# A change to a kernel

A Trainium2 kernel in raw Bass. Each change is traced through the code before it is run; then its result is given, and at the end why.

## The inputs

From the reference program:

~~~python
D_MODEL = 1024
BATCH = 1
SEQ = 512
DEPTH = 1
GRID_W = 64
CTX_LEN = 256
RET_HEADS = 4
RET_DK = 128
RET_DV = 128
RET_CHUNK = 128
WIN_HEADS = 8
WIN_KV_HEADS = 2
WIN_HEAD_DIM = 64
WINDOW = 128
WIN_BLOCK = 128
NA_HEADS = 8
NA_HEAD_DIM = 64
NA_ROWS_MAX = 8
NA_COLS = 16
N_EXPERTS = 16
EXPERT_HIDDEN = 1024
CAPACITY_FACTOR = 2
N_BRANCHES = 3
N_MOD = 6
ROPE_BASE = 10000.0
EPS = 1e-6
NEG_INF = -1e30
RET_QK = RET_HEADS * RET_DK
RET_V = RET_HEADS * RET_DV
WIN_Q = WIN_HEADS * WIN_HEAD_DIM
WIN_KV = WIN_KV_HEADS * WIN_HEAD_DIM
NA_W = NA_HEADS * NA_HEAD_DIM
IN_SPLITS = (('q_r', RET_QK), ('k_r', RET_QK), ('v_r', RET_V), ('g_r', RET_V),
             ('q_w', WIN_Q), ('k_w', WIN_KV), ('v_w', WIN_KV),
             ('q_n', NA_W), ('k_n', NA_W), ('v_n', NA_W),
             ('gates', N_BRANCHES * D_MODEL))
IN_COLS = 2 * RET_QK + 2 * RET_V + WIN_Q + 2 * WIN_KV + 3 * NA_W + N_BRANCHES * D_MODEL
KV_NAMES = ('k_r', 'v_r', 'k_w', 'v_w', 'k_n', 'v_n')
def setup_inputs(seed=0):
    out = dict(first_inputs(seed))
    for name, value in second_inputs(seed + 1).items():
        if name != "x":
            out[name + "_2"] = value
    return out
def setup_inputs(seed=0):
    import zlib
    import numpy as np
    out = dict(_drawn_inputs(seed))
    spreads = {}
    factors = {'b_mod': 2.985,
     'g_mix': 7.649,
     'g_ffn': 7.759,
     'ret_gn': 8.0,
     'win_sink': 8.0,
     'na_rpb': 8.0,
     'mla_q_norm_2': 8.0,
     'mla_kv_norm_2': 6.026,
     'gla_af_b_2': 5.416,
     'gla_ab_b_2': 5.725,
     'pool_scale_2': 4.481,
     'gla_af_w2_2': 3.973,
     'gla_ab_w2_2': 3.941,
     'gla_norm_2': 4.794}
    for name, (base, spread) in spreads.items():
        noise = np.random.default_rng([zlib.crc32(name.encode()), seed]).standard_normal(out[name].shape)
        drawn = base * np.exp(spread * noise) if base else spread * noise
        out[name] = jnp.asarray(drawn.astype(out[name].dtype))
    for name, factor in factors.items():
        out[name] = (out[name] * factor).astype(out[name].dtype)
    return out
~~~

## The kernel

This version passes the check below. Parts that the changes do not touch are left out, as marked.

~~~python
import concourse.bass as bass
from concourse import mybir
from contextlib import ExitStack
import numpy as np
P = 128
D = 1024
KT = D // P
CTX, SEQ = 256, 512
TOK = CTX + SEQ
TT = TOK // P
EPS = 1e-6
NE, CAP, FF = 16, 64, 1024
# ... lines 13 to 19 left out
ALL = ((0, 384), (384, 384))
# ... lines 21 to 24 left out
B2 = dict(q=0, kv=256, kr=384, mgate=416, px=928, pgate=1440, gq=1952, gk=2208, gv=2464, af=2976,
# ... lines 26 to 28 left out
OWN_CHUNKS = (range(TT), range(2, TT))
# ... lines 30 to 32 left out
def stream_plan():
    def cols(w, lead, name, c0, n):
        return [((name, t), w, lead, None, np.arange(c0 + t * P, c0 + t * P + P)) for t in range(n)]
    def rhs(w, lead, name, c0, n, per=2):
# ... lines 37 to 41 left out
    def mod2(l, b):
        return rhs("mod_w_2", (l,), (("mod2", l), b), b * D, D, per=1)
# ... lines 44 to 55 left out
    for f in range(0, KT, 2):
        for b, w, rows in ((0, "w_ret", None), (1, "w_win", win_rows), (2, "w_na", None)):
            for g in (f, f + 1):
                c0 = B1["gates"] + b * D + g * P
# ... lines 60 to 64 left out
        for kind in ("exp_gate", "exp_up", "exp_down"):
            both = [rhs("w_" + kind, (0, 2 * j + e), (kind, j, e), 0, FF, per=1) for e in (0, 1)]
            out += [tile for k in range(KT) for tile in (both[0][k], both[1][k])]
    for l in LAYERS:
        w = "w_in_2"
        out += cols(w, (l,), ("gq", l), B2["gq"], 2) + cols(w, (l,), ("gk", l), B2["gk"], 2)
        out += rhs(w, (l,), ("gv", l), B2["gv"], 512)
        small = np.full(P, -1)
        small[0:16] = B2["af"] + np.arange(16)
        small[32:48] = B2["ab"] + np.arange(16)
# ... lines 75 to 99 stand in the diff
def is_split(name):
# ... lines 101 to 103 left out
def is_modulation(name):
    kind = name[0] if isinstance(name[0], tuple) else (name[0],)
# ... lines 106 to 128 left out
def constants():
# ... lines 130 to 175 left out
        "t_count": np.broadcast_to(inv_count.reshape(1, -1), (P, 4 * TOK)).astype(f),
# ... lines 177 to 182 stand in the diff
    n = np.arange(P)
# ... lines 184 to 194 left out
def program(nc, dram, scratch, out):
# ... lines 196 to 212 left out
    with ExitStack() as ctx:
# ... lines 214 to 217 left out
        Hhi, Hlo = (ctx.enter_context(nc.sbuf_tensor(n, [P, KT * TOK], f32r))[:, :].rearrange("p (k t) -> p k t", k=KT)
# ... lines 219 to 228 left out
        with nc.sbuf_tensor("arena", [P, ARENA], f32) as arena:
# ... lines 230 to 234 left out
        def sem(name):
            if name not in sems:
                sems[name] = ctx.enter_context(nc.semaphore(name))
            return sems[name]
# ... lines 239 to 246 left out
        psum_full = sem("psum_full")
        group_no = {}
        def cols(*name):
            g = group_no[name]
            return psum[:, (g % 3) * 1024:(g % 3) * 1024 + 1024]
# ... lines 252 to 254 left out
        def Pm(name):
            a, b = PCOL[name]
            return par[:, a:b]
        def area(at, n):
            assert at + n <= ARENA, (at, n, ARENA)
            return arena[:, at:at + n]
        def split(ap, **kw):
            (k, v), = kw.items()
            return ap.rearrange(f"p ({k} n) -> p {k} n", **kw)
        def bank_view(ps, chunks):
            if chunks is ALL:
                return split(ps, a=2)[:, :, 0:384]
            return ps[:, 0:SEQ]
        def tok_view(ap, chunks):
            if chunks is ALL:
                return split(ap, a=2)
            return ap[:, CTX:TOK]
# ... lines 272 to 277 left out
        cond2 = split(small[:, 136:152], a=KT)
# ... lines 279 to 296 left out
        var = small[:, 436:460]
        rstd = small[:, 460:484]
# ... lines 299 to 305 left out
            def next(self, name, n=1):
                self.seen[name] = self.seen.get(name, 0) + n
                return sem(name), self.at(self.seen[name], name)
            def upto(self, name, total):
                self.seen[name] = max(total, self.seen.get(name, 0))
                return sem(name), self.at(total, name)
            def sig(self, name, n=1):
                self.made[name] = self.made.get(name, 0) + n
                self.last = (sem(name), self.made[name], name)
                return sem(name), n
            def read(self, *name):
                g = group_no[name]
                self.last = (psum_free[g % 3], g // 3 + 1, "slot")
                return psum_free[g % 3], 1
            def own(self):
                s, v, key = self.last
                return s, self.at(v, key)
            def written(self, *name):
                return psum_full, self.at(group_no[name] + 1, "groups")
            def taken(self, *name):
                g = group_no[name]
                return psum_free[g % 3], self.at(g // 3 + 1, "slot")
# ... lines 328 to 366 left out
        MRG = 9216
        mSG = split(area(MRG, 4 * TOK), a=4)
# ... lines 369 to 374 left out
        def branch_low(key, b, t, whole=arena_parts):
# ... lines 376 to 392 left out
        def gate_slot(f, b, g):
            return (3 * f + 2 * b + g - f) % 4
# ... lines 395 to 423 left out
        YG, YM, YP = (split(area(i * 3072, 3072), a=4) for i in range(3))
        G = 3072
# ... lines 426 to 432 left out
        gKT = area(G + 17152, 3072)
        def gChunk(i):
            at = G + 13056 + 4096 * i
            return (split(area(at, 512), a=4), split(area(at + 512, 512), a=4),
# ... lines 437 to 445 stand in the diff
        MW = M + 15360
        mCos, mSin = area(MW, 512), area(MW + 512, 512)
        mRaw = split(area(G + 21760, 2 * TOK), a=2)
# ... lines 449 to 461 stand in the diff
        pair_base = {n: sum(4 * len(ATT[m]) for m in PASSES[:i]) for i, n in enumerate(PASSES)}
# ... lines 463 to 476 left out
        def _(pe):
# ... lines 478 to 524 left out
            def project_tile(tile, name, chunks, first=False, src=(Hhi, Hlo), ready="hidden_ready"):
                hi, lo = weight_parts(*tile)
                ps = group(*name)
                for k in range(KT):
                    if first:
                        pe.wait_ge(*E.next(ready))
                    for n, (w, h) in enumerate(part_products(split(hi, a=KT), split(lo, a=KT), src)):
                        for ci, (c0, cn) in enumerate(chunks):
                            ins = mm(ps[:, ci * 512:ci * 512 + cn], w[:, k, :], h[:, k, c0:c0 + cn],
                                     k == 0 and n == 0, k == KT - 1 and n == 2)
                            if k == 0 and n == 0 and ci == 0:
                                refill(ins)
                ins.then_inc(psum_full, 1)
                split_reader.append((psum_full, state["g"]))
                done()
# ... lines 540 to 561 left out
            def modulation_sums(name, b, c):
                ps = group(name, "row", b)
                if state["owed"] and (name, b) != ("mod1", 1):
                    refill(mm(ps[0:2, 512:513], C("ident")[:, 0:2], C("ident")[:, 0:1], True, True))
                for k in range(KT):
                    w = weights((name, b), k)
                    for g in range(4):
                        ins = mm(ps[32 * g:32 * g + 2, 0:256], c[:, k, :], w[:, g * 256:(g + 1) * 256],
                                 k == 0, k == KT - 1)
                        if g == 0:
                            refill(ins)
                    done()
                ins.then_inc(psum_full, 1)
# ... lines 575 to 582 left out
            def token_sums(name, srcs, tiles):
                ps = group("stat", name)
                for i, src in enumerate(srcs):
                    for t in tiles:
                        at = i * TT + t
                        ins = mm(ps[:, at:at + 1], src[:, t * P:(t + 1) * P], C("ones")[:, 0:1], True, True)
                ins.then_inc(psum_full, 1)
            def spread(name, col, tiles):
                ps = group("rstd", name)
                for t in tiles:
                    ins = mm(ps[:, t * P:(t + 1) * P], rstd[:, col + t:col + t + 1].to_broadcast([P, P]),
                             C("ident"), True, True)
                ins.then_inc(psum_full, 1)
# ... lines 596 to 672 left out
            def merge(key, chunks, ys, tags, src0=0):
# ... lines 674 to 680 stand in the diff
                                project(("branch", key, b, g), w[:, :, i * P:(i + 1) * P], ys[b], 4, chunks,
                                        src0=src0)
                            done()
                            continue
# ... lines 685 to 985 left out
            for l in LAYERS:
# ... lines 987 to 996 left out
                for d in range(2):
                    for t in range(2):
                        ps = group("decay", l, d, t)
                        for ci, (c0, n) in enumerate(ALL):
                            ins = mm(ps[:, ci * 512:ci * 512 + n], w2[32 * d:32 * d + 16, t * P:(t + 1) * P],
# ... lines 1002 to 1013 stand in the diff
# ... lines 1014 to 1020 left out
# ... lines 1021 to 1026 stand in the diff
                    for cp in range(3):
# ... lines 1028 to 1039 left out
                for c in OWN_CHUNKS[l]:
# ... lines 1041 to 1043 left out
                    for d in range(2):
                        for t in range(2):
                            for s in range(4):
                                at = ((2 * d + t) * 4 + s) * 64
# ... lines 1048 to 1053 stand in the diff
                        hp = 64 * (h % 2)
                        terms = [(gV[:, c, h * P:(h + 1) * P], gAT[:, h * P:(h + 1) * P])]
                        for d in range(2):
                            if c != SCAN[d][0]:
                                terms.append((gS[hp:hp + 64, d, c, h // 2, :],
                                              QI[hp:hp + 64, 2 * d + h // 2, :]))
                        for n, (a, b) in enumerate(terms):
# ... lines 1061 to 1084 stand in the diff
                    done()
                w = weights("ukv", l)
                kv1 = mKV.rearrange("p (a n) -> p a n", a=1)
                for h in range(8):
                    project(("uk", l, h), w[:, h * 64:(h + 1) * 64].rearrange("p (a n) -> p a n", a=1),
                            kv1, 1, ALL, M=64)
# ... lines 1091 to 1112 left out
                mla_value = lambda t, hh, kt: mV[:, kt, (2 * t + hh) * 64:(2 * t + hh) * 64 + 64]
# ... lines 1114 to 1124 stand in the diff
                    ps = group("mixed", l, g)
                    for ci, (c0, n) in enumerate(own):
                        ins = mm(ps[:, ci * 512:ci * 512 + n], w[:, g, :], pO[:, g, c0:c0 + n], True, True)
# ... lines 1128 to 1136 left out
        def _(act):
# ... lines 1138 to 1151 left out
            def root(name, pick):
                act.wait_ge(*E.own())
                act_(tick[:, 7:8], C("eps"), ACT.Sqrt)
                act.wait_ge(*E.taken("stat", name))
                act_(pick(rstd), pick(var), ACT.Sqrt).then_inc(*E.sig("std_ready"))
            def pick_tokens(c0, n):
                return lambda a: a[:, c0:c0 + n]
            def pick_heads(t0, t1):
                return lambda a: split(a, h=4)[:, :, t0:t1]
            ahead_of = dict(owed=0, passed=0)
            def high():
                i = E.made.get("high_written", 0)
                if i in after_modulation[ahead_of["passed"]:]:
                    ahead_of["owed"] += 1
                    return
                n = split_tiles[i]
                act.wait_ge(*arrived(n))
                if i >= 2:
                    act.wait_ge(*split_reader[i - 2])
                act_(parts[:, i % 2, 0, :], tile_at(n), ACT.Copy).then_inc(*E.sig("high_written"))
            def high_again():
                ahead_of["passed"] += 1
                owed, ahead_of["owed"] = ahead_of["owed"], 0
                for _ in range(owed):
                    high()
            def modulation_rows(name, b):
                act.wait_ge(*E.written(name, "row", b))
                ps = cols(name, "row", b)
                for g in range(4):
                    ins = act_(modRow[name, b][0:2, g * 256:(g + 1) * 256], ps[32 * g:32 * g + 2, 0:256], ACT.Copy)
                ins.then_inc(*E.read(name, "row", b))
# ... lines 1183 to 1199 left out
            def evac(name, dst, chunks=None, n=None, func=ACT.Copy, rows=(0, P), ahead=False, **kw):
                if ahead:
                    high()
                act.wait_ge(*E.written(*name))
                ps = cols(*name)[rows[0]:rows[1], :]
                src = ps[:, 0:n] if chunks is None else bank_view(ps, chunks)
                act_(dst, src, func, **kw).then_inc(*E.read(*name))
            def attention(name, pw, y, col0, sink=False, before=None):
                pP, pT = pw
                us = units(ATT[name])
                nq, base = len(ATT[name]), pair_base[name]
                def exps(i):
                    t, hh, qi = us[i]
                    L, _ = spans(name, qi)
# ... lines 1214 to 1235 left out
                for i in range(len(us)):
# ... lines 1237 to 1240 left out
                    if i % 2:
# ... lines 1242 to 1244 left out
                        if base + i // 2 > 1:
                            act.wait_ge(*E.upto("outputs_done", base + i // 2 - 1))
                        act_(pT[:, i % 4, 0:n], ps[:, 0:n], ACT.Copy).then_inc(*E.read("T", name, i))
                collect(3)
            def gates(key, chunks):
                base = E.seen.get("merged_ready", 0)
                if key != 0:
                    act.wait_ge(*E.next("branches_ready", 4))
                for b in parted(key):
                    for t in range(4):
                        act_(branch_high(key, b, t), branch_whole(key, b, t), ACT.Copy)\
                            .then_inc(*E.sig("branch_high"))
# ... lines 1257 to 1262 stand in the diff
                            evac(("gate", key, b, g), tok_view(mSG[:, gate_slot(f, b, g), :], chunks),
                                 chunks, func=ACT.Sigmoid)
                        if b in parted(key):
                            high()
                act.wait_ge(*E.upto("merged_ready", base + KT))
# ... lines 1268 to 1271 left out
            act_(cond.rearrange("p a b -> p (a b)"), Pm("cond"), ACT.Silu).then_inc(*E.sig("cond_ready"))
            act_(cond2.rearrange("p a b -> p (a b)"), Pm("cond2"), ACT.Silu).then_inc(*E.sig("cond2_ready"))
            act_(lt1, Pm("decay"), ACT.Abs).then_inc(*E.sig("act_step"))
            act.wait_ge(*E.own())
            act_(lt2, lt1, ACT.Exp, scale=-1.0).then_inc(*E.sig("act_step"))
# ... lines 1277 to 1410 left out
            for l in LAYERS:
                own = ALL if l == 0 else IMG
                view = (lambda a: a) if l == 0 else img
# ... lines 1414 to 1429 left out
                for d in range(2):
                    for t in range(2):
# ... lines 1432 to 1434 left out
                        act_(tok_view(gT1[:, 2 * d + t, :], ALL), bank_view(ps, ALL), ACT.Abs, bias=bias)\
                            .then_inc(*E.sig("decay_abs"))
                flat = gT1.rearrange("p a n -> p (a n)")
                act.wait_ge(*E.next("decay_abs", 4))
# ... lines 1439 to 1462 stand in the diff
                    act_(QS, QS, ACT.Exp, scale=1.0 / 16)
                    ks = KS.rearrange("p d t s n -> p (d t s n)")
                    act_(ks, ks, ACT.Exp, scale=1.0 / 16)
                    act_(QI, gB[:, :, c * P:(c + 1) * P], ACT.Exp, scale=1.0 / 16)\
                        .then_inc(*E.sig("chunk_decays"))
                chunk_exps(OWN_CHUNKS[l][0])
# ... lines 1469 to 1507 stand in the diff
                act.wait_ge(*E.own())
# ... lines 1509 to 1519 stand in the diff
                    if g >= 2:
                        act.wait_ge(*E.upto("pooled", base + g - 1))
                    high()
                    act.wait_ge(*E.written("px", l, g))
                    ps = cols("px", l, g)
                    x0 = (g % 2) * (TOK + 32)
                    if l == 0:
                        act_(pX[:, x0 + 8:x0 + 8 + CTX], ps[:, 0:CTX], ACT.Copy)
                        act_(pX[:, x0 + 280:x0 + 408], ps[:, CTX:384], ACT.Copy)
# ... lines 1529 to 1535 stand in the diff
                    evac(("out", ("l", l), f), tok_view(mOUT[:, f, :], own), own, ahead=f < KT - 2)
                    act.wait_ge(*E.taken("out", ("l", l), f))
                    square(mOUT, f, view)
                root(("post", l), pick_tokens(*((0, TT) if l == 0 else (2, 4))))
        @block.vector
        def _(dve):
            E = Eng(dve, "dve")
            V = nc.vector
            stt, tt_, ts_ = V.scalar_tensor_tensor, V.tensor_tensor, V.tensor_scalar
            def add_square(k, view=lambda a: a):
                dve.wait_ge(*E.next("squares_ready", 1 if k > 1 else 2))
                dve.wait_ge(*E.own())
                tt_(view(nRs), view(nRs), view(nSq[:, (k - 1) % 3, :]), ALU.add).then_inc(*E.sig("squares_added"))
# ... lines 1549 to 1551 left out
            def inverse(c0, n):
                dve.wait_ge(*E.next("std_ready"))
# ... lines 1554 to 1570 left out
            def scale_and_part(name, gain):
                dve.wait_ge(*E.written("rstd", name))
                ps = cols("rstd", name)
                def low(k):
                    dve.wait_ge(*E.next("hidden_high"))
                    tt_(Hlo[:, k, :], H3[:, k, :], Hhi[:, k, :], ALU.subtract).then_inc(*E.sig("hidden_ready"))
# ... lines 1577 to 1600 left out
            def attention(name, pw, y, col0, sink=False):
                pP, pT = pw
                us = units(ATT[name])
                nq, base = len(ATT[name]), pair_base[name]
                def maxes(i):
                    t, hh, qi = us[i]
                    L, _ = spans(name, qi)
# ... lines 1608 to 1623 left out
                def invert(t):
                    c0, n = (t % 2) * 8, 2 * nq
# ... lines 1626 to 1784 left out
            V.tensor_copy(wKb[64:128, :], wK[64:128, :]).then_inc(*E.sig("dve_step"))
# ... lines 1786 to 1850 left out
            V.tensor_tensor_scan(eC[0:NE, :], eA[0:NE, :], eM[0:NE, :], 0.0, ALU.mult, ALU.add).then_inc(*E.sig("dve_step"))
# ... lines 1852 to 1943 left out
            for l in LAYERS:
# ... lines 1945 to 1979 left out
                chunks = lambda a: a.rearrange("p a (c n) -> p (a c) n", n=P)
# ... lines 1981 to 2011 left out
                def chunk_exponents(c):
                    QI, QS, KS, _ = gChunk(c % 2)
# ... lines 2014 to 2044 left out
                for i in range(2):
                    V.memset(gChunk(i)[3].rearrange("p a s b n -> p (a s b n)"), 0.0).then_inc(*E.sig("dve_step"))
                dve.wait_ge(*E.taken("gq", l, 1))
                chunk_exponents(OWN_CHUNKS[l][0])
                for c in OWN_CHUNKS[l]:
# ... lines 2050 to 2062 left out
                                      .to_broadcast([P, 4, 2, 32]), ALU.mult)
# ... lines 2064 to 2086 stand in the diff
                dve.wait_ge(*E.next("pool_stage_done"))
                q0, qn = (0, TT) if l == 0 else (2, 4)
                dve.wait_ge(*E.written("stat", ("qn", l)))
                ps = cols("stat", ("qn", l))
                v = var[:, q0:q0 + qn]
                V.tensor_copy(v, ps[:, q0:q0 + qn]).then_inc(*E.sig("dve_step"))
                dve.wait_ge(*E.own())
                tt_(v, v, ps[:, TT + q0:TT + q0 + qn], ALU.add).then_inc(*E.read("stat", ("qn", l)))
                dve.wait_ge(*E.taken("stat", ("qn", l)))
                ts_(v, v, 1.0 / 256, EPS, ALU.mult, ALU.add).then_inc(*E.sig("rank_variances"))
                dve.wait_ge(*E.written("stat", ("kvn", l)))
                ps = cols("stat", ("kvn", l))
                ts_(var[:, TT:2 * TT], ps[:, 0:TT], 1.0 / 128, EPS, ALU.mult, ALU.add)\
                    .then_inc(*E.read("stat", ("kvn", l)))
                inverse(q0, TT + qn)
                dve.wait_ge(*E.written("rstd", ("qn", l)))
                ps = cols("rstd", ("qn", l))
                for t in range(2):
                    dve.wait_ge(*E.taken("mq", l, t))
                    x = view(mRaw[:, t, :])
# ... lines 2107 to 2117 stand in the diff
                    V.tensor_copy(tok_view(mK[0:64, h, :], ALL), bank_view(ps[0:64, :], ALL)).then_inc(*E.read("uk", l, h))
# ... lines 2119 to 2130 left out
                V.memset(tick[:, 1:2], 0.0).then_inc(*E.sig("dve_stage_done"))
# ... lines 2132 to 2142 stand in the diff
                    stt(y, bank_view(ps, own), Pm("pscale" + L)[:, g:g + 1], y, ALU.mult, ALU.mult).then_inc(*E.read("mixed", l, g))
                dve.wait_ge(*E.taken("mixed", l, 3))
                V.tensor_copy(tick[:, 5:6], YP[:, 3, TOK - 1:TOK]).then_inc(*E.sig("branches_ready", 4))
# ... lines 2146 to 2148 left out
                dve.wait_ge(*E.written("rstd", ("post", l)))
# ... lines 2150 to 2158 left out
        def _(pool):
# ... lines 2160 to 2165 left out
            def low(n=1):
                for _ in range(n):
                    i = E.made.get("tile_split", 0)
                    t = split_tiles[i]
                    pool.wait_ge(*E.next("high_written"))
                    G_.tensor_tensor(parts[:, i % 2, 1, :], tile_at(t), parts[:, i % 2, 0, :],
                                     ALU.subtract).then_inc(*E.sig("tile_split"))
# ... lines 2173 to 2197 left out
            pool.wait_ge(*E.written("gate", 0, 2, KT - 1))
            pool.dma_start(R3[:, :, CTX:TOK], dram["acts"][:, :, CTX:TOK]).then_inc(sem("residual_reloaded"), 16)
            pool.dma_start(R3[:, :, 0:CTX], dram["ctx2"]).then_inc(sem("ctx2_loaded"), 16)
# ... lines 2201 to 2205 left out
            pool.dma_start(eWR, dram["router"]).then_inc(sem("router_loaded"), 16)
            for l in LAYERS:
                if l == 0:
                    pool.wait_ge(*E.next("ctx2_loaded", 16))
                    pool.wait_ge(*E.next("residual_ready", 3 * KT))
# ... lines 2211 to 2223 stand in the diff
                pool.wait_ge(*E.next("dve_stage_done"))
                pool.dma_start(pCnt, dram["t_count"]).then_inc(sem("counts_loaded"), 16)
# ... lines 2226 to 2230 left out
                        ins = G_.memset(pX[:, b * (TOK + 32) + 8:b * (TOK + 32) + 264], 0.0)
# ... lines 2232 to 2241 stand in the diff
                    for n in range(g + 1):
                        o = pS[:, (n % 2) * w:(n % 2 + 1) * w]
# ... lines 2244 to 2246 left out
                        G_.tensor_tensor(o[:, new:w - new], a[:, new - s1:w - new - s1],
                                                a[:, new + s2:w - new + s2], ALU.add).then_inc(*E.sig("pool_step"))
# ... lines 2249 to 2256 left out
                    for x0, c0, n in segs:
# ... lines 2258 to 2264 stand in the diff
                pool.dma_start(R3, scratch).then_inc(sem("residual_reloaded"), 16)
                low(6)
                pool.wait_ge(sem("residual_reloaded"), 16 * (l + 2))
# ... lines 2268 to 2273 left out
        def _(sp):
            def load(u, s, used=None):
                if used is not None:
                    sp.wait_ge(sem("weights_used"), used)
                sp.dma_start(slot(s), dram["weights"][u, :, :]).then_inc(loaded[s], 16)
# ... lines 2279 to 2311 left out
    for i, (name, w, lead, rows, cols) in enumerate(plan):
# ... lines 2313 to 2350 left out
def kernel(**inputs):
# ... lines 2352 to 2365 left out
    nc = bacc.Bacc("TRN2", target_bir_lowering=False, num_devices=1)
# ... lines 2367 to 2372 stand in the diff
    got = run_bass_kernel_spmd(nc, [arrays], core_ids=[0]).results[0]["out_x"]
    return got.transpose(1, 0, 2).reshape(D, SEQ).T.reshape(1, SEQ, D)
~~~

## The check

Each version is built for the chip and then run in the instruction-level simulator with its race detector on. The run must end, and the outputs must be finite and agree with the reference within bounds. A version can fail by a data race, a semaphore race, a deadlock, NaN or inf, wrong values, a read of memory that it has not written, or a refusal by the build. The simulator fills memory that was never written with NaN and refuses most reads of bytes that still belong to an earlier tile.

## Change 1, to the kernel above

~~~diff
--- before.py
+++ after.py
@@ -75,25 +75,29 @@
         small[64:96] = B2["kr"] + np.arange(32)
         out.append((("small", l), w, (l,), None, small))
         out.append((("decay_w2", l), None, (l,), None, None))
+        fill = cols(w, (l,), ("mkv", l), B2["kv"], 1) + cols(w, (l,), ("ggate", l), B2["ggate"], 4)
+        fill += cols(w, (l,), ("mgate", l), B2["mgate"], 4)
+        for g in range(4):
+            fill += cols(w, (l,), ("pgate", l, g), B2["pgate"] + g * P, 1)
         mq = cols(w, (l,), ("mq", l), B2["q"], 2)
         if l == 0:
-            mq = mod2(1, 0) + mq[:1] + mod2(1, 1) + mq[1:] + mod2(1, 2)
-        out += mq + cols(w, (l,), ("ggate", l), B2["ggate"], 4)
-        out += cols(w, (l,), ("mkv", l), B2["kv"], 1)
+            out += mod2(1, 0) + fill[0:2] + mod2(1, 1) + fill[2:3] + mod2(1, 2) + fill[3:12]
+        else:
+            out += fill[0:12]
+        out += mq + fill[12:]
         for h in (0, 4):
             out.append((("uq", l, h), "mla_w_uq_2", (l,), None, np.arange(h * 96, h * 96 + 384)))
         ukv = np.arange(8)[:, None] * 128 + np.arange(64)[None, :]
         out.append((("ukv", l), "mla_w_ukv_2", (l,), None, np.r_[ukv.ravel(), ukv.ravel() + 64]))
-        out += cols(w, (l,), ("mgate", l), B2["mgate"], 4)
         for g in range(4):
             out += cols(w, (l,), ("px", l, g), B2["px"] + g * P, 1)
-            out += cols(w, (l,), ("pgate", l, g), B2["pgate"] + g * P, 1)
-        out.append((("pool_w", l), None, (l,), None, None))
         for f in range(0, KT, 2):
             for b, wb in ((0, "w_branch_mla_2"), (1, "w_branch_pool_2"), (2, "w_branch_gla_2")):
                 for g in (f, f + 1):
                     c0 = B2["merge"] + b * D + g * P
                     out.append((("gate", l, b, g), w, (l,), None, np.arange(c0, c0 + P)))
+                if (f, b) == (0, 0):
+                    out.append((("pool_w", l), None, (l,), None, None))
                 out.append((("branch", l, b, f), wb, (l,), None, np.arange(f * P, f * P + 2 * P)))
         out += cols("w_out_2", (l,), ("w_out", l), 0, KT)
     return out
@@ -177,6 +181,15 @@
     }
 GRID_ROWS, GRID_COLS = 8, 64
 IMG_CHUNKS = ((0, CTX), (CTX, SEQ))
+FILLERS = 13
+FILL_DECAYS = (6, 8)
+FILL_STATES = 2
+KEY_DECAYS_AT = (2, 6)
+def filler(l, i):
+    if i == 0:
+        return ("mkv", l), 0
+    kind, t = (("ggate", l), ("mgate", l))[(i - 1) // 4] if i < 9 else None, (i - 1) % 4
+    return (kind, t) if i < 9 else (("pgate", l, t), 0)
 COL_TILES = {5: np.r_[56:64, 0:8], 2: np.arange(8, 24), 3: np.arange(24, 40), 4: np.arange(40, 56)}
 COL_PAIRS = ((5, 2), (2, 3), (3, 4), (4, 5))
 def column_bias(rpb):
@@ -437,9 +450,8 @@
                     area(at + 1024, 2048).rearrange("p (d t s n) -> p d t s n", d=2, t=2, s=4),
                     area(at + 3072, 1024).rearrange("p (a s b n) -> p a s b n", a=4, s=4, b=2))
         gAT = area(G + 21248, 512)
-        gSq = split(area(G + 13056, 3072), a=4)
-        gRs = split(area(G + 17152, 3072), a=4)
-        SILU = split(area(G + 20224, 2 * TOK), a=2)
+        gSq = split(area(12288, 3072), a=4)
+        gGate = split(area(15360, 3072), a=4)
         M = 6144
         mQ, mK = split(area(M, 6144), a=8), split(area(M + 6144, 6144), a=8)
         mV = split(area(M + 12288, 3072), a=TT)
@@ -449,13 +461,14 @@
         mKV = area(MW + 1024 + 2 * TOK, TOK)
         mKR = area(3072, TOK)
         mTp = area(3072 + TOK, TOK)
-        mSil = split(area(23040, 2 * TOK), a=2)
+        mGate = split(area(21632, 3072), a=4)
+        lastFill = area(22528, TOK)
         mSq = split(area(9216, 3 * TOK), a=3)
-        PB = 9216
+        PB = 12288
         pX = area(PB, 2 * (TOK + 32))
-        pCnt = split(area(PB + 4096, 4 * TOK), a=4)
-        pS = area(PB + 8192, 2 * (TOK + 32))
-        pO = split(area(PB + 10240, 4 * TOK), a=4)
+        pCnt = split(area(PB + 1600, 4 * TOK), a=4)
+        pS = area(PB + 4672, 2 * (TOK + 32))
+        pO = split(area(PB + 6272, 4 * TOK), a=4)
         def units(qts):
             return [(t, hh, qi) for t in range(4) for qi in range(len(qts)) for hh in range(2)]
         ATT = {n: range(2) if n[0] == "mlac" else range(4) for n in PASSES}
@@ -674,7 +687,8 @@
                 for f in range(0, KT, 2):
                     for b in range(3):
                         for g in (f, f + 1):
-                            project_tile(("gate", *tags, b, g), ("gate", key, b, g), chunks)
+                            if key == 0 or (f, b) != (0, 0):
+                                project_tile(("gate", *tags, b, g), ("gate", key, b, g), chunks)
                         if b not in parted(key):
                             w = split(weights("branch", *tags, b, f), a=4)
                             for i, g in enumerate((f, f + 1)):
@@ -1002,12 +1016,15 @@
                                      gSM[32 * d:32 * d + 16, c0:c0 + n], True, True)
                         ins.then_inc(psum_full, 1)
                 done()
-                for t in range(2):
-                    if l == 0:
-                        modulation_sums(("mod2", 1), t, cond2)
+                def fill(i):
+                    name = filler(l, i)
+                    project_tile(name, ("fill", l, i), ALL if i == 0 else own)
+                def query(t):
                     project_tile((("mq", l), t), ("mq", l, t), own)
-                if l == 0:
-                    modulation_sums(("mod2", 1), 2, cond2)
+                for i in range(FILL_DECAYS[l]):
+                    if l == 0 and i in (0, 2, 3):
+                        modulation_sums(("mod2", 1), (0, 2, 3).index(i), cond2)
+                    fill(i)
                 pe.wait_ge(*E.next("decayed_keys", 2))
                 for d in range(2):
                     for cp in range(3):
@@ -1021,6 +1038,8 @@
                 if l == 0:
                     for b in range(3):
                         modulation_turn(("mod2", 1), b)
+                for i in range(FILL_DECAYS[l], FILL_DECAYS[l] + FILL_STATES):
+                    fill(i)
                 for p in range(TT // 2):
                     pe.wait_ge(*E.taken("gv", l, p))
                 for d in range(2):
@@ -1048,6 +1067,10 @@
                                 ins = mm(ps[:, at:at + 64], KS[:, d, t, s, :],
                                          QZ[:, 2 * d + t, s, :, :].rearrange("p b n -> p (b n)"), True, True)
                     ins.then_inc(psum_full, 1)
+                    if c < TT - 2:
+                        fill(FILLERS - 1 - (TT - 2) + c)
+                    else:
+                        query(c - (TT - 2))
                     pe.wait_ge(*E.next("chunk_weights"))
                     ps = group("Y", l, c)
                     for h in range(4):
@@ -1061,24 +1084,22 @@
                             at = (h % 2) * 512 + (h // 2) * P
                             ins = mm(ps[:, at:at + P], a, b, n == 0, n == len(terms) - 1)
                     ins.then_inc(psum_full, 1)
-                pe.wait_ge(*E.next("head_squares", 4))
-                token_sums(("gla", l), [gSq[:, h, :] for h in range(4)], OWN_CHUNKS[l])
-                project_tile((("ggate", l), 0), ("ggate", l, 0), own)
-                pe.wait_ge(*E.next("rstd_ready"))
-                for h in range(4):
-                    spread(("gla", l, h), h * TT, OWN_CHUNKS[l])
-                for t in range(1, 4):
-                    project_tile((("ggate", l), t), ("ggate", l, t), own)
-                project_tile((("mkv", l), 0), ("mkv", l), ALL)
                 pe.wait_ge(*E.next("head_squares", 2))
                 token_sums(("qn", l), [mSq[:, 0, :], mSq[:, 1, :]], OWN_CHUNKS[l])
                 pe.wait_ge(*E.next("head_squares"))
                 token_sums(("kvn", l), [mSq[:, 2, :]], range(TT))
+                fill(FILLERS - 1)
                 pe.wait_ge(*E.next("rstd_ready"))
                 spread(("qn", l), 0, OWN_CHUNKS[l])
                 spread(("kvn", l), TT, range(TT))
+                pe.wait_ge(*E.next("head_squares", 4))
+                token_sums(("gla", l), [gSq[:, h, :] for h in range(4)], OWN_CHUNKS[l])
                 pe.wait_ge(*E.next("rank_norms", 3))
                 for hb in (0, 4):
+                    if hb:
+                        pe.wait_ge(*E.next("rstd_ready"))
+                        for h in range(4):
+                            spread(("gla", l, h), h * TT, OWN_CHUNKS[l])
                     w = weights("uq", l, hb)[:, 0:768].rearrange("p (a n) -> p a n", a=2)
                     for h in range(hb, hb + 4):
                         project(("uq", l, h), w[:, :, (h - hb) * 96:(h - hb + 1) * 96], mRaw, 2, own, M=96)
@@ -1114,11 +1135,10 @@
                 attention(("mla", l), mla_score(CTX, True), mla_value, attn_area(MW))
                 if l == 0:
                     attention(("mlac", 0), mla_score(0, False), mla_value, attn_area(MW))
-                for t in range(4):
-                    project_tile((("mgate", l), t), ("mgate", l, t), own)
                 for g in range(4):
                     project_tile((("px", l, g), 0), ("px", l, g), own)
-                    project_tile((("pgate", l, g), 0), ("pgate", l, g), own)
+                for g in range(2):
+                    project_tile(("gate", l, 0, g), ("gate", ("l", l), 0, g), own)
                 w = split(weights("pool_w", l)[:, 0:512], a=4)
                 for g in range(4):
                     pe.wait_ge(*E.next("pooled"))
@@ -1257,6 +1277,8 @@
                 for f in range(0, KT, 2):
                     for b in range(3):
                         for g in (f, f + 1):
+                            if key != 0 and (f, b) == (0, 0):
+                                continue
                             high()
                             if (f, b) >= (0, 2):
                                 act.wait_ge(*E.taken("branch", key, *gate_before(f, b, g)))
@@ -1439,24 +1461,44 @@
                 act_(flat, flat, ACT.Exp, scale=-1.0).then_inc(*E.sig("act_step"))
                 act.wait_ge(*E.own())
                 act_(flat, flat, ACT.Ln, bias=1.0).then_inc(*E.sig("gla_ln"))
-                if l == 0:
-                    modulation_rows(("mod2", 1), 0)
-                    high_again()
+                def staged(s):
+                    return sem(f"spilled{s}"), 16 * E.made.get(f"spilled{s}", 0)
+                def fill(i):
+                    s = i % 2
+                    stage = mRaw[:, s, :] if i < FILLERS - 1 else lastFill
+                    cols_of = ALL if i == 0 else own
+                    if i < FILLERS - 1 and staged(s)[1]:
+                        act.wait_ge(*staged(s))
+                    evac(("fill", l, i), tok_view(stage, cols_of), cols_of, ahead=True)
+                    act.wait_ge(*E.own())
+                    c0 = 0 if cols_of is ALL else CTX
+                    act.dma_start(dram["spill"][i, :, c0:TOK], stage[:, c0:TOK]).then_inc(sem(f"spilled{s}"), 16)
+                    E.made[f"spilled{s}"] = E.made.get(f"spilled{s}", 0) + 1
+                def query(t):
+                    act.wait_ge(*staged(t))
+                    evac(("mq", l, t), tok_view(mRaw[:, t, :], own), own, ahead=True)
+                def decay_fill(i):
+                    if l == 0 and i in (0, 2, 3):
+                        modulation_rows(("mod2", 1), (0, 2, 3).index(i))
+                        high_again()
+                    fill(i)
+                decay_fill(0)
+                decay_fill(1)
                 act.wait_ge(*E.next("scans_ready"))
                 last = gB.rearrange("p a (c n) -> p (a c) n", n=P)[:, :, P - 1:P]
                 act_(expT.rearrange("p (a b) -> p a b", b=1), last, ACT.Exp, scale=1.0 / 16)\
                     .then_inc(*E.sig("chunk_decay_ready"))
-                for t in range(2):
-                    evac(("mq", l, t), tok_view(mRaw[:, t, :], own), own, ahead=True)
-                    if l == 0:
-                        modulation_rows(("mod2", 1), 1 + t)
-                        high_again()
-                act.wait_ge(*E.next("key_exponents"))
-                act_(flat, flat, ACT.Exp, scale=1.0 / 16).then_inc(*E.sig("key_decays"))
+                for i in range(2, FILL_DECAYS[l]):
+                    decay_fill(i)
+                    if i == KEY_DECAYS_AT[l]:
+                        act.wait_ge(*E.next("key_exponents"))
+                        act_(flat, flat, ACT.Exp, scale=1.0 / 16).then_inc(*E.sig("key_decays"))
                 for d in range(2):
                     for cp in range(3):
                         at = d * 1536 + cp * 512
                         evac(("KT", l, d, cp), gKT[:, at:at + 512], n=512)
+                for i in range(FILL_DECAYS[l], FILL_DECAYS[l] + FILL_STATES):
+                    fill(i)
                 def chunk_exps(c):
                     QI, QS, KS, _ = gChunk(c % 2)
                     act.wait_ge(*E.next("chunk_exponents"))
@@ -1469,39 +1511,45 @@
                 for c in OWN_CHUNKS[l]:
                     if c + 1 < TT:
                         chunk_exps(c + 1)
+                    if c < TT - 2:
+                        fill(FILLERS - 1 - (TT - 2) + c)
+                    else:
+                        query(c - (TT - 2))
                     act.wait_ge(*E.written("Y", l, c))
                     ps = cols("Y", l, c)
                     y = YG[:, :, c * P:(c + 1) * P].rearrange("p (t b) n -> p t b n", b=2)
                     src = split(ps, b=2)[:, :, 0:256].rearrange("p b (t n) -> p t b n", t=2)
                     act_(y, src, ACT.Copy).then_inc(*E.read("Y", l, c))
                 act.wait_ge(*E.taken("Y", l, TT - 1))
-                for h in range(4):
-                    act_(view(gSq[:, h, :]), view(YG[:, h, :]), ACT.Square).then_inc(*E.sig("head_squares"))
-                root(("gla", l), pick_heads(0 if l == 0 else 2, TT))
-                base = 8 * l
-                for t in range(4):
-                    if t >= 2:
-                        act.wait_ge(*E.upto("silu_used", base + t - 1))
-                    evac(("ggate", l, t), tok_view(SILU[:, t % 2, :], own), own, func=ACT.Silu, ahead=True)
-                act.wait_ge(*E.own())
                 act_(tick[:, 0:1], C("eps"), ACT.Copy).then_inc(*E.sig("act_stage_done"))
                 act.wait_ge(*E.next("dve_stage_done"))
                 act.wait_ge(*E.next("pool_stage_done"))
+                c0 = 0 if l == 0 else CTX
+                spilled = lambda i: dram["spill"][i:i + 4, :, c0:TOK].rearrange("a p n -> p a n")
+                act.dma_start(mKV, dram["spill"][0, :, :]).then_inc(sem("latent_reloaded"), 16)
+                act.dma_start(gGate[:, :, c0:TOK], spilled(1)).then_inc(sem("gates_reloaded"), 16)
                 act_(mKR[64:96, :], gSM[64:96, :], ACT.Copy).then_inc(*E.sig("rope_key_ready"))
                 act.wait_ge(*E.next("rope_key_ready"))
                 for t in range(2):
                     act_(view(mSq[:, t, :]), view(mRaw[:, t, :]), ACT.Square).then_inc(*E.sig("head_squares"))
-                act.wait_ge(*E.written("mkv", l))
-                ps = cols("mkv", l)
-                act_(tok_view(mSq[:, 2, :], ALL), bank_view(ps, ALL), ACT.Square)\
-                    .then_inc(*E.sig("head_squares"))
-                evac(("mkv", l), tok_view(mKV, ALL), ALL, ahead=True)
+                act.wait_ge(*E.next("latent_reloaded", 16))
+                act_(mSq[:, 2, :], mKV, ACT.Square).then_inc(*E.sig("head_squares"))
                 act.wait_ge(*E.next("rank_variances"))
                 root(("kvn", l), pick_tokens(0 if l == 0 else 2, 2 * TT if l == 0 else 2 * TT - 2))
+                for h in range(4):
+                    act_(view(gSq[:, h, :]), view(YG[:, h, :]), ACT.Square).then_inc(*E.sig("head_squares"))
+                fill(FILLERS - 1)
+                root(("gla", l), pick_heads(0 if l == 0 else 2, TT))
                 for h in range(8):
+                    if h == 4:
+                        act.wait_ge(*E.next("gates_reloaded", 16))
+                        for t in range(4):
+                            act_(view(gGate[:, t, :]), view(gGate[:, t, :]), ACT.Silu).then_inc(*E.sig("silu_ready"))
                     evac(("uq", l, h), tok_view(mQ[0:96, h, :], own), own, rows=(0, 96), scale=96 ** -0.5)
                 for t in range(TT):
                     evac(("uv", l, t), mV[:, t, :], n=512)
+                for s in range(2):
+                    act.wait_ge(*staged(s))
                 attention(("mla", l), attn_area(MW), YM, CTX)
                 if l == 0:
                     attention(("mlac", 0), attn_area(MW), YM, 0, before=("mla", 0))
@@ -1509,11 +1557,8 @@
                 act_(tick[:, 0:1], C("eps"), ACT.Copy).then_inc(*E.sig("act_stage_done"))
                 act.wait_ge(*E.next("dve_stage_done"))
                 act.wait_ge(*E.next("pool_stage_done"))
-                base = 8 * l + 4
-                for t in range(4):
-                    if t >= 2:
-                        act.wait_ge(*E.upto("silu_used", base + t - 1))
-                    evac(("mgate", l, t), tok_view(mSil[:, t % 2, :], own), own, func=ACT.Silu, ahead=True)
+                act.dma_start(mGate[:, :, c0:TOK], spilled(5)).then_inc(sem("gates_reloaded"), 16)
+                act.dma_start(YP[:, :, c0:TOK], spilled(9)).then_inc(sem("pool_gates_reloaded"), 16)
                 act.wait_ge(*E.next("pads_zero"))
                 base = E.seen.get("pooled", 0)
                 for g in range(4):
@@ -1529,7 +1574,15 @@
                         act_(pX[:, x0 + 408:x0 + 792], ps[:, 512:896], ACT.Copy).then_inc(*E.read("px", l, g))
                     else:
                         act_(pX[:, x0 + 280:x0 + 792], ps[:, 0:SEQ], ACT.Copy).then_inc(*E.read("px", l, g))
-                    evac(("pgate", l, g), tok_view(YP[:, g, :], own), own, func=ACT.Silu, ahead=True)
+                    if g in (1, 2):
+                        act.wait_ge(*E.next(("gates_reloaded", "pool_gates_reloaded")[g - 1], 16))
+                        for t in range(4):
+                            y = view((mGate, YP)[g - 1][:, t, :])
+                            act_(y, y, ACT.Silu).then_inc(*E.sig("silu_ready"))
+                for g in range(2):
+                    high()
+                    evac(("gate", ("l", l), 0, g), tok_view(mSG[:, gate_slot(0, 0, g), :], own), own,
+                         func=ACT.Sigmoid)
                 act.wait_ge(*E.upto("pooled", base + 4))
                 gates(("l", l), own)
                 for f in range(KT):
@@ -2064,23 +2117,6 @@
                     ins.then_inc(*E.read("A", l, c))
                     dve.wait_ge(*E.taken("A", l, c))
                     tt_(gAT, gAT, back, ALU.add).then_inc(*E.sig("chunk_weights"))
-                own_cols = lambda a: split(a, h=4)[:, :, 0 if l == 0 else 2:TT]
-                dve.wait_ge(*E.written("stat", ("gla", l)))
-                ps = cols("stat", ("gla", l))
-                ts_(own_cols(var), own_cols(ps[:, 0:4 * TT]), 1.0 / P, EPS, ALU.mult, ALU.add)\
-                    .then_inc(*E.read("stat", ("gla", l)))
-                dve.wait_ge(*E.next("std_ready"))
-                V.reciprocal(own_cols(rstd), own_cols(rstd)).then_inc(*E.sig("rstd_ready"))
-                for h in range(4):
-                    dve.wait_ge(*E.written("rstd", ("gla", l, h)))
-                    y = view(YG[:, h, :])
-                    stt(y, y, Pm("glan" + L), view(cols("rstd", ("gla", l, h))[:, 0:TOK]), ALU.mult, ALU.mult)\
-                        .then_inc(*E.read("rstd", ("gla", l, h)))
-                dve.wait_ge(*E.taken("rstd", ("gla", l, 3)))
-                for t in range(4):
-                    dve.wait_ge(*E.taken("ggate", l, t))
-                    y = view(YG[:, t, :])
-                    tt_(y, y, view(SILU[:, t % 2, :]), ALU.mult).then_inc(*E.sig("silu_used"))
                 dve.wait_ge(*E.own())
                 V.memset(tick[:, 1:2], 0.0).then_inc(*E.sig("dve_stage_done"))
                 dve.wait_ge(*E.next("act_stage_done"))
@@ -2107,11 +2143,30 @@
                     stt(x, x, Pm("qnorm" + L)[:, t:t + 1], view(ps[:, 0:TOK]), ALU.mult, ALU.mult)\
                         .then_inc(*E.sig("rank_norms"))
                 spread_done(("qn", l))
-                dve.wait_ge(*E.taken("mkv", l))
+                dve.wait_ge(*E.next("latent_reloaded", 16))
                 dve.wait_ge(*E.written("rstd", ("kvn", l)))
                 stt(mKV, mKV, Pm("kvnorm" + L), cols("rstd", ("kvn", l))[:, 0:TOK], ALU.mult, ALU.mult)\
                     .then_inc(*E.sig("rank_norms"))
                 spread_done(("kvn", l))
+                own_cols = lambda a: split(a, h=4)[:, :, 0 if l == 0 else 2:TT]
+                dve.wait_ge(*E.written("stat", ("gla", l)))
+                ps = cols("stat", ("gla", l))
+                ts_(own_cols(var), own_cols(ps[:, 0:4 * TT]), 1.0 / P, EPS, ALU.mult, ALU.add)\
+                    .then_inc(*E.read("stat", ("gla", l)))
+                dve.wait_ge(*E.next("std_ready"))
+                V.reciprocal(own_cols(rstd), own_cols(rstd)).then_inc(*E.sig("rstd_ready"))
+                for h in range(4):
+                    dve.wait_ge(*E.written("rstd", ("gla", l, h)))
+                    y = view(YG[:, h, :])
+                    stt(y, y, Pm("glan" + L), view(cols("rstd", ("gla", l, h))[:, 0:TOK]), ALU.mult, ALU.mult)\
+                        .then_inc(*E.read("rstd", ("gla", l, h)))
+                dve.wait_ge(*E.taken("rstd", ("gla", l, 3)))
+                for t in range(4):
+                    dve.wait_ge(*E.next("silu_ready"))
+                    y = view(YG[:, t, :])
+                    ins = tt_(y, y, view(gGate[:, t, :]), ALU.mult)
+                ins.then_inc(*E.sig("dve_step"))
+                dve.wait_ge(*E.own())
                 for h in range(8):
                     dve.wait_ge(*E.written("uk", l, h))
                     ps = cols("uk", l, h)
@@ -2132,11 +2187,11 @@
                 dve.wait_ge(*E.next("act_stage_done"))
                 dve.wait_ge(*E.next("pool_stage_done"))
                 for t in range(4):
-                    dve.wait_ge(*E.taken("mgate", l, t))
+                    dve.wait_ge(*E.next("silu_ready"))
                     y = view(YM[:, t, :])
-                    tt_(y, y, view(mSil[:, t % 2, :]), ALU.mult).then_inc(*E.sig("silu_used"))
+                    tt_(y, y, view(mGate[:, t, :]), ALU.mult)
                 for g in range(4):
-                    dve.wait_ge(*E.taken("pgate", l, g))
+                    dve.wait_ge(*E.next("silu_ready"))
                     dve.wait_ge(*E.written("mixed", l, g))
                     ps = cols("mixed", l, g)
                     y = tok_view(YP[:, g, :], own)
@@ -2211,13 +2266,13 @@
                 else:
                     pool.wait_ge(*E.own())
                 pool.dma_start(scratch, R3).then_inc(sem("residual_saved"), 16)
-                low(17)
+                low(24)
                 pool.wait_ge(*E.own())
                 G_.memset(tick[:, 2:3], 0.0).then_inc(*E.sig("pool_stage_done"))
                 pool.wait_ge(*E.next("act_stage_done"))
                 pool.wait_ge(*E.next("dve_stage_done"))
                 pool.dma_start(area(MW, 1024), dram["t_mla"]).then_inc(sem("mla_tables_loaded"), 16)
-                low(1)
+                low(2)
                 pool.wait_ge(*E.own())
                 G_.memset(tick[:, 2:3], 0.0).then_inc(*E.sig("pool_stage_done"))
                 pool.wait_ge(*E.next("act_stage_done"))
@@ -2232,10 +2287,9 @@
                 ins.then_inc(*E.sig("pads_zero"))
                 pool.wait_ge(*E.next("pads_zero"))
                 pool.wait_ge(*E.next("counts_loaded", 16))
-                low(4)
                 for g in range(4):
+                    pool.wait_ge(*E.taken("px", l, g))
                     low()
-                    pool.wait_ge(*E.taken("px", l, g))
                     u = pX[:, (g % 2) * (TOK + 32):(g % 2 + 1) * (TOK + 32)]
                     a, w = u, TOK + 32
                     lo = 0
@@ -2258,7 +2312,6 @@
                         ins = G_.tensor_tensor(pO[:, g, c0:c0 + n], pO[:, g, c0:c0 + n], u[:, x0:x0 + n],
                                                ALU.subtract)
                     ins.then_inc(*E.sig("pooled"))
-                    low()
                 low(24 + 4 * len(parted(("l", l))))
                 pool.wait_ge(*E.written("gate", ("l", l), 2, KT - 1))
                 pool.wait_ge(*E.next("residual_saved", 16))
@@ -2367,6 +2420,7 @@
     f32 = mybir.dt.float32
     dram = {k[3:]: nc.dram_tensor(k, v.shape, f32, kind="ExternalInput").ap() for k, v in arrays.items()}
     out = nc.dram_tensor("out_x", (P, KT, SEQ), f32, kind="ExternalOutput").ap()
+    dram["spill"] = nc.dram_tensor("spilled_projections", (FILLERS, P, TOK), f32, kind="Internal").ap()
     dram["values"] = nc.dram_tensor("neighbourhood_values", (SEQ, 512), f32, kind="Internal").ap()
     scratch = nc.dram_tensor("saved_residual", (P, KT, TOK), f32, kind="Internal").ap()
     program(nc, dram, scratch, out)
~~~

### Trace

1. The hunks in order.
 - stream_plan: the tiles mkv, ggate, mgate and pgate become `fill` (1+4+4+4 = 13), ahead of mq; pool_w moves behind the first two gate tiles of a layer.
 - Constants: FILLERS 13, FILL_DECAYS (6, 8), FILL_STATES 2, `filler(l, i)`.
 - Arena: gSq goes to 12288..15360, gGate to 15360..18432, mGate to 21632..24704, lastFill to 22528..23296, PB to 12288; SILU, gRs and mSil go.
 - TensorE: fills in the decay, state and chunk phases; mq queries at the last two chunks; gla sums moved into the MLA part; two gates ahead of `mixed`.
 - ScalarE: evacuates fills to mRaw slots or lastFill, DMAs them to dram["spill"] with semaphores spilled0 and spilled1, reloads them with latent_reloaded, gates_reloaded and pool_gates_reloaded.
 - VectorE: the gla normalisation moves after the kv norm; silu_ready replaces silu_used.
 - GpSimd: `low` counts 17→24, 1→2, 4 removed, one per px.
 - kernel(): the DRAM tensor spill (13, P, 768).

2. Weight order against consumption. For l=0 the plan gives mod2 b0, fill[0:2], mod2 b1, fill[2:3], mod2 b2, fill[3:12], mq, fill[12]. TensorE runs modulation_sums before i=0, 2 and 3: sums0, fill 0, 1, sums1, fill 2, sums2, fill 3, 4, 5. Then state fills 6, 7. The chunk loop has c = 0..3 with FILLERS-1-4+c = 8..11, and c = 4, 5 with query 0, 1. Then fill(12). This equals the plan. For l=1: 8 decay fills 0..7, state fills 8, 9; OWN_CHUNKS[1] = 2..5, so c=2, 3 give 10, 11, then queries. All 13 are consumed once, in order. Tile names: filler(0) = ("mkv", l), 0; i=1..4 ggate t 0..3; i=5..8 mgate; i=9..12 ("pgate", l, t), 0 with t=(i-1)%4 = 0..3. They match `cols` names (name, t).

3. After that: uq 0, uq 4, ukv, px 0..3, gate 0, gate 1, pool_w, branch 0, gates of b=1. TensorE takes px ×4, gates g=0, 1, pool_w, then merge, which skips (f,b)=(0,0) gates for key != 0 and takes branch 0. That agrees. Merge's key for the first block is 0, so it is unaffected.

4. ScalarE order against TensorE PSUM slots (three slots, g % 3). TensorE l=0: decay 4 groups, sums0, f0, f1, sums1, f2, sums2, f3..f5, KT ×6, state groups, f6, f7. ScalarE: rows0, f0, f1, scans_ready, chunk_decay, rows1, f2, rows2, f3..f5, with key_decays after i=2, KT ×6, then fills. TensorE waits for decayed_keys ×2 only after f5; nothing on the printed lines makes ScalarE wait for a later TensorE group. In l=1 key_decays comes after i=6 while TensorE waits after fill 7: ScalarE's wait for key_exponents depends on VectorE scans. No cycle shows. modulation_turn groups sit between KT and f6, and VectorE lines for them are left out; they are unchanged.

5. `high`/`low` counts. split_tiles order is the plan's, and per split tile ScalarE calls high once (ahead=True) and GpSimd low once. First GpSimd phase, low(24): split tiles in l=0 up to pool_stage_done. Formerly 17: gq 2, gk 2, gv 4 or so, small, mq 2, ggate 4, and others. Old: X + mq 2 + ggate 4 (+ mkv lookahead) = 17. The lookahead by high is one to two tiles. New before the stage: X + 12 fills + 2 mq. Difference: old tiles by that point X+6, new X+14, which is +8; but low rises by 7. Old 17 could include X = 11 with 17 = X+6. With gq 2, gk 2, gv split into per=2 pieces (KT 8 / 2 = 4 k pairs or 512 columns) 4, small 1 = 9, X = 9 gives mkv and one beyond; so 17 = 9+6+2: a lookahead of two. New then 9+14 = 23, plus fill 12 = 24, lookahead one. Next phase: old low(1), new low(2).

6. Cumulative check: old total through the second phase 18, then 4 (mgate... ) in 4, then per g two → 8, total 30, and then 24+4*parted. New: 24+2+4 = 30. Split tiles are 9+2+4+1+4+8 = 28 per layer before gates in both, so totals agree with two ahead carried. Does TensorE need low for a tile that GpSimd reaches only after a barrier? New phase 1 tiles relative to lookahead: the total done through phase one is the split index 24 counted from a start offset. If the start offset is k tiles already split, phase one covers k+24. The old total of 30 leaves 22 gates, the branch tiles and w_out 8 to be handled next. Under the old: phase one needed at least X+6 tiles; TensorE projects mkv (old) without act_stage_done, although ScalarE evacuates later; low(17) covered it or low(1) did.

7. Does ScalarE's high wait on a GpSimd low? high(i) waits split_reader[i-2], a TensorE reader of that buffer, and so needs tile i-2 lowed and projected. Phase one ScalarE: highs in fills 0..11 and queries 2, total 14 plus the earlier gq/gk/gv/small ones. Old phase-one highs: mq 2 + ggate 4 = 6. Old low(17) = Y + 6 so Y = 11; new highs = 11 + 14 = 25, low 24? modulation: `high` defers when `i in after_modulation[...]`, owed until high_again, so all owed are repaid and counts are equal to calls. Old phase two: mkv high 1, low(1). So old low matched Y+6 = 17 with Y = 11 if exact. New phase two: fill(12) high 1, low(2). Total new highs through phase two: Y+15, old Y+7: difference 8; lows 26 against 18: difference 8. So in total they agree, and in phase one the GpSimd is one short by this split, taken in phase two.

8. Is the one short low in phase one fatal? The 25th high of the phase is made at query(1) (evac ahead). Its tile is two ahead of the one then projected, if highs run two ahead: mq tile 1 is being evacuated, the tile highed is the next or the one after, i.e. fill 12's successor or fill 12. TensorE needs in phase one all tiles through mq 1. With 9 tiles gq..small and 14 more, 23 tiles; 24 lows starting one or two ahead reach at least mq 1 if the start is not behind. high(i) at the 25th waits for split_reader[i-2], the projection of tile i-2, which lows before cover. The final high writes the slot i%2, whose reader is done. GpSimd waits at act_stage_done, which ScalarE reaches without that low: query(1)'s evac waits E.written("mq", l, 1), needing only mq 1's low. Low order is tied to high_written values, so later consumption is safe. For px: GpSimd low after `taken("px")`, and fewer lows in between: before px 0 the lows done reach 26 cumulative, i.e. fill 12 and two further tiles if two ahead: px 0, px 1. Then after px g taken, low. px 1's low must be done or available: available. The ScalarE side through px: evac of px has one high() each, 4 highs, 4 lows. Consistent: the ScalarE high comes before the wait for px g.

9. Then two highs for the gates, `gates` with 22 remaining highs plus 4*parted: 24 + 4*parted in GpSimd. Matches: 2 + 22. GpSimd starts them after `pooled` 4; TensorE projects gates 0, 1 ahead of `mixed`; their lows: gate 0 and 1 are two ahead at px 2, px 3, so done. low for px g comes before the pooling of g, after taken px g. With pooled 1 required for px 2 (g >= 2): `E.upto("pooled", base+g-1)` gives base+1 at g=2, ScalarE waits first, then high. No cycle.

10. Lookahead: does TensorE need gate 0's split before low can be made? ScalarE's wait `silu` reload at g=1 is on its own DMA. Gate evac waits high first: high index two ahead waits split_reader of its i-2, which is gate 0 itself, lowed at g=2. TensorE projects it if a PSUM slot is free: px 1..3 read, fine. Closed.

11. Spill staging. fill(i): s=i%2, waits spilled{s} to its total before overwriting mRaw[s]. mRaw lies at G+21760 = 24832..26368. gAT ends 3072+21248+512 = 24832. gChunk 1: 3072+13056+4096 = 20224..24320. No overlap. `act.wait_ge(*E.own())` after evac waits on psum_free, set at the evacuation's completion, so the DMA reads written bytes. Semaphore: one spilled per slot, but the previous DMA on it was waited before the next, except lastFill (i=12, s=0): staged(0) was waited by query(0). Then one in flight each. The `E.own()` after a fill: `last` set by E.read. The high inside evac calls sig before, so own is the read. Good.

12. lastFill 22528..23296: within mKV's neighbourhood? M=6144, MW=21504; mCos/mSin 21504..22528; mKV = MW+1024+1536 = 24064..24832. So lastFill is 22528..23296, free of tables, and inside attn_area(MW)'s region perhaps, which is why staged is waited before attention. VectorE's part in attention: maxes write negmax, in `small`, after scores, and its pT copies wait for the T groups, which follow the `exps`; pP writing is in `exps`, on ScalarE, after the staged waits. What VectorE rope temporaries use between 22528 and 24064 is left out (mTp is at 3840).

13. gSq 12288..15360 and gGate 15360..18432 at use: mK 12288..18432. They must be done before mK is written. VectorE writes mK after the gate multiply and own(). gSq read by TensorE token_sums, which completes before VectorE's stat wait. mQ is 6144..12288; mSq 9216..11520 in mQ, read by token_sums before rank_norms. ScalarE evacuates uq into mQ after. mV: 18432..21504; fine. VectorE writing mK rows 64:96 (rope) is on left-out lines, 2119-2130, which follow the uk copies. gGate reload DMA is issued after dve_stage_done and pool_stage_done: gChunk bytes 16128.. retired by then; gKT at 20224 irrelevant. QZ's old readers on TensorE: the last Y was taken by ScalarE. Good.

14. DMA read-after-write in DRAM. latent reload reads spill[0]; its writing DMA (slot 0) was waited by later staged(0). gates spilled(1): 1..4, waited by later fills of the same slot. spilled(5) → 5..8, spilled(9) → 9..12: fill 12's and 11's completion is waited at `for s in range(2): act.wait_ge(*staged(s))`. Closed. In l=1, spill[i] is rewritten while l=0 reloads are done: waited with latent_reloaded, gates_reloaded and pool_gates_reloaded. gates_reloaded counts 16 per DMA, two per layer, next() each; the first is waited at h==4 before the second is issued.

15. latent_reloaded is waited by ScalarE and VectorE, each with own counters: 16, 32. mGate 21632..24704 overlaps attn area and MW tables, loaded after the act/dve stage; counts loaded pCnt at 13888..16960, pS 16960..18560, pO 18560..21632: ends exactly at mGate. pX 12288..13888. The pool writes into 12288 after dve and act stage_done. YP = 6144..9216, overlaid by mQ 6144..9216, retired after attention. mSG 9216..12288 now lies below PB: that permits early gates. mSG's old bytes (mQ) are retired by then. mOUT is in a left-out line.

16. TensorE/VectorE order of gla: TensorE waits head_squares 2, 1, then 4 in order; ScalarE emits mq 2, kv 1, gla 4. rstd_ready: kvn inverse first, then gla. TensorE order: stat qn, stat kvn, fill 12, rstd qn, rstd kvn, stat gla, then uq 0..3, rstd gla. ScalarE: root(kvn), gSq, fill(12), root(gla), uq. The root writes rstd: root(gla) writes rstd while `inverse` results of kvn are read by TensorE spreads. `act.wait_ge(*E.taken("stat", ("gla", l)))` precedes; stat gla follows the spreads on TensorE, and VectorE's take follows rank_norms. var likewise: VectorE writes var for gla after ScalarE's root read (std_ready waited in inverse). Closed.

17. PSUM slots: gla spreads are four groups; VectorE takes each after written. uq 0..3 evacuated by ScalarE in order; at h==4 ScalarE waits gates_reloaded only. VectorE needs silu_ready, produced before uq 4, and what ScalarE needs of VectorE by then (the take of stat gla, the rank_norms behind uq 0..3) comes before VectorE's silu_ready wait. TensorE at hb=4 waits rstd_ready, which needs ScalarE's std_ready from root(gla), before uq 0. The wait for `rank_norms` is TensorE's. No cycle. VectorE's in-place `stt` on YG, then tt_ after `taken` of h 3: own engine waits suffice.

18. mGate multiply: tt_ now has no increment for YM; VectorE's later signal is `tick` after `taken("mixed", l, 3)`. The DVE queue is strict FIFO, but the Trainium skill (VectorE page) says no wait does not make a read-after-write safe on one engine, and cross-engine readers of YM (branch parts, TensorE) get branches_ready. VectorE completes in order: `mixed` stt increments fire at completion after the YM tt_ in a FIFO pipeline; the earlier multiplies for gGate use the same idiom with the last one signalled. The old line signalled each, though silu_used was awaited only for t up to 1. Thus the final ones were ordered by the same FIFO.

19. YG's cross-engine readers in the merge (gates' branch_high, TensorE) wait branches_ready. pO: read by TensorE after pooled, closed. silu_ready counts: 4 + 4 + 4 per layer, consumed 4+4+4 by VectorE. The silu for YP is in place, waited on before stt. The early gates' mSG slots gate_slot(0,0,0)=0 and (0,0,1)=1; consumers in merge run in order. The `seen` base for merged_ready in gates is untouched.

20. Forecast: the orders, counts and overlays agree. The riskiest new access is the spill[12] reload into YP, closed by `for s in range(2): act.wait_ge(*staged(s))`. Left-out rope temporaries and the exact lookahead are the remaining doubt; a pass is expected.

Verdict before the run: it passes the check (chance of passing: 66 in 100).

### Result

The version passed the check. It also gave the right result on a Trainium2 chip.

## Why change 1 passed

A near version failed with a data race:

~~~text
RaceCondition: Single-core race (core 0)
WRITE(arena) without proper synchronization with prior op READ(arena) that updates spilled0 to 112, but this WRITE only waited on spilled0 >= 96. The prior op is SDMA packets on HWDGE queue of Activation (qActDynamicHW) engines 0,1,2,3,4,5,6,7,8,9,10,11,12,13,14,15 (#31 on engine 0).
Prior Instruction I-14482 : ACT DMACopy wait:S[psum_free2]>=139 out=[dt.float32@spilled_projections_set+1179648:[[768, 128], [1, 768]]] in=[dt.float32@arena_set+22528:[[26507, 128], [1, 768]]] queue=qActDynamicHW mode=Copy oob_is_err=True cce_op=AluOpType.bypass single_packet=False ant_dge_precooked=True  update:S[spilled0]+=16
[cut]
~~~

From that version to this one:

~~~diff
--- before.py
+++ after.py
@@ -1549,4 +1549,6 @@
                 for t in range(TT):
                     evac(("uv", l, t), mV[:, t, :], n=512)
+                for s in range(2):
+                    act.wait_ge(*staged(s))
                 attention(("mla", l), attn_area(MW), YM, CTX)
                 if l == 0:
@@ -1556,6 +1558,4 @@
                 act.wait_ge(*E.next("dve_stage_done"))
                 act.wait_ge(*E.next("pool_stage_done"))
-                for s in range(2):
-                    act.wait_ge(*staged(s))
                 act.dma_start(mGate[:, :, c0:TOK], spilled(5)).then_inc(sem("gates_reloaded"), 16)
                 act.dma_start(YP[:, :, c0:TOK], spilled(9)).then_inc(sem("pool_gates_reloaded"), 16)
~~~

The riskiest access is the last spill. `fill(FILLERS - 1)` evacuates into `lastFill = area(22528, TOK)`, and `act.dma_start(dram["spill"][i, :, c0:TOK], stage[:, c0:TOK])` reads those bytes after ScalarE has moved on. No later fill of that layer waits for it, and the region at `MW` is handed to `attn_area(MW)`.

What keeps it right is `for s in range(2): act.wait_ge(*staged(s))` before `attention(("mla", l), attn_area(MW), YM, CTX)`: ScalarE waits for the full count of both spill semaphores before it starts the attention work.

The near version had that loop after attention, just before the reloads. Its message names the DMA: source `arena_set+22528`, destination offset 1179648 = 12 × 128 × 768, so spill entry 12, taking `spilled0` to 112. The count fits: layer 0 spills i = 0, 2, ..., 12, seven DMAs of 16. A later write into the arena had waited only for `spilled0 >= 96`, the sixth, so it could overwrite the stage while the DMA still read it. The message is cut before the writer; likely it is an attention write. The rule, from the message and the DMA page: only the full completion count shows that a DMA is done with its bytes.

The trace in hindsight. Step 12 decided it: `lastFill` lies in the attention region, "which is why staged is waited before attention"; step 14 names the same line for the reloads.

Step 4 is false where it lists "KT ×6, state groups, f6, f7": the diff puts the state fills behind `modulation_turn` and ahead of `pe.wait_ge(*E.taken("gv", l, p))` and the group loops that follow. Its conclusion about ScalarE's waits does not rest on that order.

Step 1 puts all 13 fills "ahead of mq"; `out += mq + fill[12:]` puts the last one behind, as step 2 then says.

Steps 5 to 8 guess the split count; steps 12 and 15 leave rope temporaries and `mOUT` on left-out lines. The pass shows that neither hides a fault; it does not confirm the guessed count.

To carry over. When a projection is staged in the arena and spilled by DMA, check that the last spill of each stage is waited for to its full count before the next owner of those bytes writes, not merely before the reload.
